# Block buffer placement, reload order and temporary reuse in the seven-product (Winograd-form) query and gate projection loop

A Trainium2 kernel in raw Bass, reviewed for correctness before it was run.

## The reference

~~~python
import jax, jax.numpy as jnp
from jax import lax
import numpy as np
D_MODEL = 2048
BATCH = 1
SEQ = 128
DEPTH = 1
DEC_BATCH = 1
DEC_SEQ = 512
PAST_LEN = 256
GRID_W = 64
N_HEADS = 16
N_KV_HEADS = 4
HEAD_DIM = 128
Q_GROUP = N_HEADS // N_KV_HEADS
ATTN_WIDTH = N_HEADS * HEAD_DIM
KV_WIDTH = N_KV_HEADS * HEAD_DIM
WINDOW = 128
BLOCK = 128
CONV_WIDTH = D_MODEL // 2
CONV_KERNEL = 31
N_EXPERTS = 16
D_EXPERT = D_MODEL // 2
EC_FACTOR = 2
ROPE_BASE = 10000.0
EPS = 1e-6
N_MOD = 6
NEG = -1e30
SPLITS = (2 * CONV_WIDTH,
          2 * CONV_WIDTH + ATTN_WIDTH,
          2 * CONV_WIDTH + ATTN_WIDTH + KV_WIDTH,
          2 * CONV_WIDTH + ATTN_WIDTH + 2 * KV_WIDTH,
          2 * CONV_WIDTH + ATTN_WIDTH + 2 * KV_WIDTH + D_MODEL)
IN_COLS = 2 * CONV_WIDTH + ATTN_WIDTH + 2 * KV_WIDTH + 2 * D_MODEL
kernel_name = "hybrid_diffusion_conformer_swa_ec_step"
def rmsnorm(x, g):
    xf = x.astype(jnp.float32)
    y = xf * lax.rsqrt(jnp.mean(xf * xf, axis=-1, keepdims=True) + EPS)
    return y.astype(x.dtype) * g
def modulate_params(cond, w_ada, b_ada):
    m = jax.nn.silu(cond) @ w_ada + b_ada
    return jnp.split(m[:, None, :], N_MOD, axis=-1)
def rope_2d(x):
    n = x.shape[1]
    rows = n // GRID_W
    row = jnp.broadcast_to(jnp.arange(rows)[:, None], (rows, GRID_W)).reshape(-1).astype(jnp.float32)
    col = jnp.broadcast_to(jnp.arange(GRID_W)[None, :], (rows, GRID_W)).reshape(-1).astype(jnp.float32)
    half = HEAD_DIM // 2
    quarter = half // 2
    inv = ROPE_BASE ** (-jnp.arange(quarter, dtype=jnp.float32) / quarter)
    def rot(xh, pos):
        ang = pos[:, None] * inv[None, :]
        cos = jnp.cos(ang)[None, :, None, :]
        sin = jnp.sin(ang)[None, :, None, :]
        x1 = xh[..., :quarter].astype(jnp.float32)
        x2 = xh[..., quarter:].astype(jnp.float32)
        return jnp.concatenate([x1 * cos - x2 * sin, x1 * sin + x2 * cos], axis=-1)
    out = jnp.concatenate([rot(x[..., :half], row), rot(x[..., half:], col)], axis=-1)
    return out.astype(x.dtype)
def conformer_conv(u, w_dw, b_dw, ln_g, ln_b, w_pw2):
    a, gt = jnp.split(u, 2, axis=-1)
    z = a * jax.nn.sigmoid(gt)
    pad = CONV_KERNEL // 2
    z = lax.conv_general_dilated(z, w_dw[:, None, :], window_strides=(1,),
                                 padding=[(pad, pad)],
                                 dimension_numbers=('NWC', 'WIO', 'NWC'),
                                 feature_group_count=CONV_WIDTH) + b_dw
    zf = z.astype(jnp.float32)
    mu = jnp.mean(zf, axis=-1, keepdims=True)
    var = jnp.mean(jnp.square(zf - mu), axis=-1, keepdims=True)
    z = ((zf - mu) * lax.rsqrt(var + EPS)).astype(z.dtype) * ln_g + ln_b
    return jax.nn.silu(z) @ w_pw2
def sink_softmax_av(sc, vals, sink):
    sk = sink.astype(jnp.float32).reshape(N_KV_HEADS, Q_GROUP)[None, :, :, None, None]
    m = jnp.maximum(jnp.max(sc, axis=-1, keepdims=True), sk)
    p = jnp.exp(sc - m)
    den = jnp.sum(p, axis=-1, keepdims=True) + jnp.exp(sk - m)
    w = (p / den).astype(vals.dtype)
    return jnp.einsum('bkgqs,bskd->bqkgd', w, vals)
def context_attention(q, k, v, sink):
    b, s = q.shape[:2]
    nb = s // BLOCK
    scale = HEAD_DIM ** -0.5
    qb = q.reshape(b, nb, BLOCK, N_KV_HEADS, Q_GROUP, HEAD_DIM).transpose(1, 0, 2, 3, 4, 5)
    def one(qblk):
        sc = jnp.einsum('bqkgd,bskd->bkgqs', qblk, k).astype(jnp.float32) * scale
        return sink_softmax_av(sc, v, sink)
    out = lax.map(one, qb)
    return out.transpose(1, 0, 2, 3, 4, 5).reshape(b, s, ATTN_WIDTH)
def latent_attention(q, k, v, ck, cv, sink):
    b, n = q.shape[:2]
    nb = n // BLOCK
    span = BLOCK + 2 * WINDOW
    scale = HEAD_DIM ** -0.5
    kp = jnp.pad(k, ((0, 0), (WINDOW, WINDOW), (0, 0), (0, 0)))
    vp = jnp.pad(v, ((0, 0), (WINDOW, WINDOW), (0, 0), (0, 0)))
    qb = q.reshape(b, nb, BLOCK, N_KV_HEADS, Q_GROUP, HEAD_DIM).transpose(1, 0, 2, 3, 4, 5)
    def one(args):
        j, qblk = args
        start = j * BLOCK
        kw = lax.dynamic_slice_in_dim(kp, start, span, axis=1)
        vw = lax.dynamic_slice_in_dim(vp, start, span, axis=1)
        qpos = start + jnp.arange(BLOCK)
        kpos = start - WINDOW + jnp.arange(span)
        valid = (jnp.abs(qpos[:, None] - kpos[None, :]) <= WINDOW) & (kpos >= 0)[None, :] & (kpos < n)[None, :]
        s_loc = jnp.einsum('bqkgd,bskd->bkgqs', qblk, kw).astype(jnp.float32) * scale
        s_loc = jnp.where(valid[None, None, None], s_loc, NEG)
        s_ctx = jnp.einsum('bqkgd,bskd->bkgqs', qblk, ck).astype(jnp.float32) * scale
        sc = jnp.concatenate([s_loc, s_ctx], axis=-1)
        vals = jnp.concatenate([vw, cv], axis=1)
        return sink_softmax_av(sc, vals, sink)
    out = lax.map(one, (jnp.arange(nb), qb))
    return out.transpose(1, 0, 2, 3, 4, 5).reshape(b, n, ATTN_WIDTH)
def expert_choice_ffn(h, w_r, b_r, w_g, w_u, w_d):
    shp = h.shape
    xt = h.reshape(-1, D_MODEL)
    n = xt.shape[0]
    cap = EC_FACTOR * n // N_EXPERTS
    logits = (xt @ w_r).astype(jnp.float32) + b_r.astype(jnp.float32)
    aff = jax.nn.softmax(logits, axis=-1)
    gate, idx = lax.top_k(aff.T, cap)
    xe = xt[idx]
    hid = jax.nn.silu(jnp.einsum('ecd,edf->ecf', xe, w_g)) * jnp.einsum('ecd,edf->ecf', xe, w_u)
    ye = jnp.einsum('ecf,efd->ecd', hid, w_d) * gate[..., None].astype(xe.dtype)
    out = jnp.zeros_like(xt).at[idx.reshape(-1)].add(ye.reshape(-1, D_MODEL))
    return out.reshape(shp)
def trunk_layer(x, mod, n1g, w_in, conv_dw, conv_dw_b, conv_ln_g, conv_ln_b, w_conv_out,
                sink, w_attn_out, w_out, n2g, w_router, b_router, w_eg, w_eu, w_ed,
                ctx_k=None, ctx_v=None):
    sh1, sc1, g1, sh2, sc2, g2 = mod
    b, n, _ = x.shape
    h = rmsnorm(x, n1g) * (1 + sc1) + sh1
    u = h @ w_in
    glu_in, q, k, v, ga, gb = jnp.split(u, SPLITS, axis=-1)
    conv_out = conformer_conv(glu_in, conv_dw, conv_dw_b, conv_ln_g, conv_ln_b, w_conv_out)
    q = q.reshape(b, n, N_HEADS, HEAD_DIM)
    k = k.reshape(b, n, N_KV_HEADS, HEAD_DIM)
    v = v.reshape(b, n, N_KV_HEADS, HEAD_DIM)
    if ctx_k is None:
        att = context_attention(q, k, v, sink)
    else:
        att = latent_attention(rope_2d(q), rope_2d(k), v, ctx_k, ctx_v, sink)
    attn_out = att @ w_attn_out
    mixed = (jax.nn.sigmoid(ga) * conv_out + jax.nn.sigmoid(gb) * attn_out) @ w_out
    x = x + g1 * mixed
    h2 = rmsnorm(x, n2g) * (1 + sc2) + sh2
    x = x + g2 * expert_choice_ffn(h2, w_router, b_router, w_eg, w_eu, w_ed)
    return x, k, v
def setup_inputs(seed: int = 0) -> dict:
    key = jax.random.key(seed)
    ks = jax.random.split(key, 32)
    f32 = jnp.float32
    nrm = lambda k, shp, s: jax.random.normal(k, shp, f32) * s
    D = D_MODEL
    return {
        "x_prompt": nrm(ks[0], (BATCH, SEQ, D), 1.0),
        "x_sample": nrm(ks[1], (DEC_BATCH, DEC_SEQ, D), 1.0),
        "c": nrm(ks[2], (DEC_BATCH, D), 1.0),
        "cache_k": nrm(ks[3], (DEC_BATCH, DEPTH, PAST_LEN, N_KV_HEADS, HEAD_DIM), 1.0),
        "cache_v": nrm(ks[4], (DEC_BATCH, DEPTH, PAST_LEN, N_KV_HEADS, HEAD_DIM), 1.0),
        "c_ctx": nrm(ks[5], (D,), 1.0),
        "w_ada": nrm(ks[6], (DEPTH, D, N_MOD * D), 0.5 * D ** -0.5),
        "b_ada": nrm(ks[7], (DEPTH, N_MOD * D), 0.01),
        "norm1_g": 1.0 + nrm(ks[8], (DEPTH, D), 0.01),
        "w_in": nrm(ks[9], (DEPTH, D, IN_COLS), D ** -0.5),
        "conv_dw": nrm(ks[10], (DEPTH, CONV_KERNEL, CONV_WIDTH), CONV_KERNEL ** -0.5),
        "conv_dw_b": nrm(ks[11], (DEPTH, CONV_WIDTH), 0.01),
        "conv_ln_g": 1.0 + nrm(ks[12], (DEPTH, CONV_WIDTH), 0.01),
        "conv_ln_b": nrm(ks[13], (DEPTH, CONV_WIDTH), 0.01),
        "w_conv_out": nrm(ks[14], (DEPTH, CONV_WIDTH, D), CONV_WIDTH ** -0.5),
        "attn_sink": nrm(ks[15], (DEPTH, N_HEADS), 0.5),
        "w_attn_out": nrm(ks[16], (DEPTH, ATTN_WIDTH, D), ATTN_WIDTH ** -0.5),
        "w_out": nrm(ks[17], (DEPTH, D, D), D ** -0.5),
        "norm2_g": 1.0 + nrm(ks[18], (DEPTH, D), 0.01),
        "w_router": nrm(ks[19], (DEPTH, D, N_EXPERTS), D ** -0.5),
        "b_router": nrm(ks[20], (DEPTH, N_EXPERTS), 0.01),
        "w_exp_gate": nrm(ks[21], (DEPTH, N_EXPERTS, D, D_EXPERT), D ** -0.5),
        "w_exp_up": nrm(ks[22], (DEPTH, N_EXPERTS, D, D_EXPERT), D ** -0.5),
        "w_exp_down": nrm(ks[23], (DEPTH, N_EXPERTS, D_EXPERT, D), D_EXPERT ** -0.5),
        "final_norm_g": 1.0 + nrm(ks[24], (D,), 0.01),
    }
def reference(x_prompt, x_sample, c, cache_k, cache_v, c_ctx, w_ada, b_ada, norm1_g, w_in,
              conv_dw, conv_dw_b, conv_ln_g, conv_ln_b, w_conv_out, attn_sink, w_attn_out,
              w_out, norm2_g, w_router, b_router, w_exp_gate, w_exp_up, w_exp_down,
              final_norm_g):
    xp = x_prompt
    xs = x_sample
    new_k = []
    new_v = []
    for l in range(DEPTH):
        lp = (norm1_g[l], w_in[l], conv_dw[l], conv_dw_b[l], conv_ln_g[l], conv_ln_b[l],
              w_conv_out[l], attn_sink[l], w_attn_out[l], w_out[l], norm2_g[l],
              w_router[l], b_router[l], w_exp_gate[l], w_exp_up[l], w_exp_down[l])
        mod_ctx = modulate_params(c_ctx[None, :], w_ada[l], b_ada[l])
        mod_lat = modulate_params(c, w_ada[l], b_ada[l])
        xp, k_ctx, v_ctx = trunk_layer(xp, mod_ctx, *lp)
        new_k.append(k_ctx)
        new_v.append(v_ctx)
        xs, _, _ = trunk_layer(xs, mod_lat, *lp, ctx_k=cache_k[:, l], ctx_v=cache_v[:, l])
    state_k = jnp.stack(new_k, axis=1)
    state_v = jnp.stack(new_v, axis=1)
    y_prompt = rmsnorm(xp, final_norm_g)
    y_sample = rmsnorm(xs, final_norm_g)
    return (y_prompt, y_sample, state_k, state_v)
_drawn_inputs = setup_inputs
def setup_inputs(seed=0):
    import zlib
    import numpy as np
    out = dict(_drawn_inputs(seed))
    spreads = {}
    factors = {'cache_k': 6.151,
     'cache_v': 5.115,
     'b_ada': 4.327,
     'norm1_g': 5.971,
     'conv_dw_b': 8.0,
     'conv_ln_g': 8.0,
     'conv_ln_b': 8.0,
     'attn_sink': 8.0,
     'norm2_g': 8.0,
     'b_router': 8.0,
     'final_norm_g': 5.661}
    for name, (base, spread) in spreads.items():
        noise = np.random.default_rng([zlib.crc32(name.encode()), seed]).standard_normal(out[name].shape)
        drawn = base * np.exp(spread * noise) if base else spread * noise
        out[name] = __import__('jax').numpy.asarray(drawn.astype(out[name].dtype))
    for name, factor in factors.items():
        out[name] = (out[name] * factor).astype(out[name].dtype)
    return out
~~~

## The kernel before

This version passed the check below.

Parts that the change does not touch are left out, as marked.

~~~python
import concourse.bass as bass
from concourse import mybir
from concourse.alu_op_type import AluOpType as ALU
F32 = mybir.dt.float32
F32R = mybir.dt.float32r
U32 = mybir.dt.uint32
ACT = mybir.ActivationFunctionType
AX = mybir.AxisListType.X
ds = bass.ds
D = 2048
KT = D // 128
NL = 512
NC = 128
N = NL + NC
PAST = 256
NH, NKV, HD = 16, 4, 128
GROUP = NH // NKV
CW = D // 2
CT = CW // 128
TAPS = 31
PAD = TAPS // 2
NE = 16
FT = (D // 2) // 128
CAPL, CAPC = 2 * NL // NE, 2 * NC // NE
CAP = CAPL + CAPC
EPS = 1e-6
SCALE = HD ** -0.5
NEG = -1e30
HALF = N // 2
ZW = PAD + NL + 2 * PAD + NC + PAD
CO = ZW - 2 * PAD
UNIT = 2048
RAW, SPL = 4, 2
A1, QN, GN, SN, TN, CN, ON = 2 * KT, 24, 16, 32, 16, 8, 16
ADA = 6 * KT
U = 4
US = 8
G_Q = A1 - 2
LAG = 4
G_S = A1 + 2
KH = KT // 2
PAIRS = (QN + GN - NKV) // 2
PLAIN = NKV // 2
FAST = PAIRS - PLAIN
FIRST = 4 * PLAIN
MM_ALL = FIRST + 7 * FAST
SKIP = QN + GN - NKV
G_T = G_S + 3 * SN
G_C = G_T + TN
G_O = G_C + CN
G_E = G_O + ON
CREDIT = SPL
CONDW = 62
SLOTS = CAP
PIECES = 2 * KT + 2 * FT
EU = PIECES // 2
ERING = 12
LEAD = ERING - 2
AHEAD = 3
ROW = D + 16
TURNS = 6
# ... lines 62 to 68 left out
def build(nc, a, out):
    def sem(name):
        return nc.alloc_semaphore(name)
# ... lines 72 to 93 left out
    SMALL = o
# ... lines 95 to 151 left out
    blocks, o = at("blocks", [128, 4, KH * 128], F32, o)
    blk = [blocks[:, place, :] for place in (0, 2, 3, 1)]
    bhi, o = at("bhi", [128, 3, KH * 128], F32R, o)
    blo, o = at("blo", [128, 2, KH * 128], F32R, o)
# ... lines 156 to 164 left out
    t3hi, o = at("t3hi", [128, KH, HALF], F32R, o)
    stmp, o = at("stmp", [128, KH * 128], F32, o)
    hls, _ = at("hls", [128, KT, N], F32, X0 + KT * N * 4)
    assert o <= Z0
# ... lines 169 to 235 left out
    pu = nc.alloc_psum_tensor("pu", [128, 4, 512], F32)
    ps = nc.alloc_psum_tensor("ps", [128, 2, 512], F32)
    pt = nc.alloc_psum_tensor("pt", [128, 2, 512], F32)
    def dr(name, shape):
        return nc.dram_tensor(name, shape, F32).ap()
# ... lines 241 to 244 left out
    b12_d = nc.dram_tensor("kept_block", [2, 128, KH, HALF], F32R).ap()
# ... lines 246 to 295 left out
    sq_mm, rstd_stored = sem("sq_mm"), sem("rstd_stored")
    lgt_made = sem("lgt_made")
    rt_pe, rt_vec, rt_act = sem("rt_pe"), sem("rt_vec"), sem("rt_act")
    ex_hi, ex_lo, ex_mm = sem("ex_hi"), sem("ex_lo"), sem("ex_mm")
    xe_loaded, xe_made = sem("xe_loaded"), sem("xe_made")
    psu_mm, psu_hi, psu_lo = sem("psu_mm"), sem("psu_hi"), sem("psu_lo")
    hid_silu, hid_done = sem("hid_silu"), sem("hid_done")
    y_made, y_free, y_added = sem("y_made"), sem("y_free"), sem("y_added")
    y_last, fin_scaledp = sem("y_last"), sem("fin_scaledp")
    hot_made, last_mm, last_sum, fin_sqv = attn_lo, post_tr, mix_lo, ln_lo
    last_hi, last_lo = attn_hi, h_lo
    st_mm, sp_hi, sp_lo = sem("st_mm"), sem("sp_hi"), sem("sp_lo")
    s_made, e1_made, combined = sem("s_made"), sem("e1_made"), sem("combined")
    t_made, t_hi, t_lo = sem("t_made"), sem("t_hi"), sem("t_lo")
    kept, zrow_stored, zt_loaded = sem("kept"), [sem("zrow_stored0"), sem("zrow_stored1")], sem("zt_loaded")
    blk_loaded, b12_loaded = slot_loaded[4:8], kept
    fin_tr, fin_act, fin_vec, fin_c = st_mm, sp_hi, sp_lo, combined
    fin_scaled, fin_sq, fin_root = s_made, e1_made, t_hi
    fin_stored = sem("fin_stored")
    passed = sem("passed")
    SEGS = [(0, 0, 0, HALF), (HALF, 1, 0, NL - HALF), (NL, 1, NL - HALF, HALF)]
    def used_slot(n):
        return 16 if n < 4 else 16 * PAIRS if n < 8 else 0
    def base_landed(q):
        return (slot_loaded[10], 32 * NE + 16) if q == 4 else (raw_loaded[q], 16 * ((G_E + RAW - 1 - q) // RAW) + 16)
    def att_steps():
        return [(h, j) for h in range(GROUP) for j in range(NL // 128 + 1)]
    STEPS = att_steps()
    NS = len(STEPS)
    CUT = [min(3 * k, NS) for k in range(US + 1)]
    ON_MM = CREDIT + QN + GN + SN + TN + 2 * CN
    ROLE = (0, 0, None, 2, 1, 3, 0)
    def place(v, role):
        return 3 if role == 3 else (0, 2, 1)[((0, 2, 1).index(role) + v) % 3]
    def home(v, n):
        return place(v, ROLE[n])
    def product(v, n):
        return FIRST + 7 * v + n
    def half(form, hi):
        return {"B11": (hhi if hi else hlo)[:, 0:KH, 0:HALF], "B21": (hhi if hi else hlo)[:, KH:KT, 0:HALF],
                "B12": (hhi if hi else hlo)[:, 0:KH, HALF:N], "B22": (hhi if hi else hlo)[:, KH:KT, HALF:N],
                "T1": (t1hi if hi else t1lo)[:, :, :], "T2": (t2hi if hi else t2lo)[:, :, :],
                "T3": (t3hi if hi else t3lo)[:, :, :], "T4": (hhi if hi else hlo)[:, 0:KH, HALF:N]}[form]
    def made(form, k):
        if form[0] == "B":
            return half(form, False)[:, k, :].bitcast(F32)
        return {"T1": t1s, "T2": t2s, "T3": t3s, "T4": hls[:, 0:KH, HALF:N]}[form][:, k, :]
    def banks(v):
        return (pu[:, 3, 0:HALF], ps[:, 0, 0:HALF], ps[:, 1, 0:HALF]) if v % 2 else tuple(
            pu[:, c, 0:HALF] for c in range(3))
    def keys_of(j):
        lo, hi = max(0, j - 1), min(NL // 128, j + 2)
        return lo, hi
    def sync_program(sp):
        def load(src, slot, use, first=False):
            if not first:
                sp.wait_ge(raw_freed[slot], 2 * use)
            sp.dma_start(raw[:, slot, :], src).then_inc(raw_loaded[slot], 16)
        sp.dma_start(cond[:, :, :], a["cond"]).then_inc(cond_loaded, 16)
        for c in range(4):
            sp.dma_start(xin[:, 4 * c:4 * c + 4, :], a["x"][:, 4 * c:4 * c + 4, :]).then_inc(slot_loaded[c], 16)
        for d in range(2):
            sp.dma_start(wfirst[:, d, :], a["w_in"][d]).then_inc(first_loaded[d], 16)
        for j in range(A1):
            load(a["w_ada"][ada_of(j)], *ada_use(j), first=j < RAW)
        for d in (2, 3):
            load(a["w_in"][d], *raw_use(G_Q, 1, U, 0, d))
        def load_block(u, b, at_):
            d, h = NKV + 2 * u + b // 2, b % 2
            sp.dma_start(blk[at_], a["w_in"][d][:, KH * 128 * h:KH * 128 * h + KH * 128]).then_inc(blk_loaded[at_], 16)
        sp.wait_ge(h_lo, KT)
        for u in range(PLAIN + 1):
            for n, b in enumerate((0, 2, 1, 3)):
                if u:
                    sp.wait_ge(sp_lo, 4 * (u - 1) + n + 1)
                load_block(u, b, b)
        for v in range(1, FAST):
            sp.wait_ge(sp_lo, product(v - 1, 3) + 1)
            load_block(PLAIN + v, 0, place(v, 0))
            sp.wait_ge(sp_lo, product(v - 1, 4) + 1)
            sp.wait_ge(s_made, 4 * v)
            load_block(PLAIN + v, 2, place(v, 2))
            sp.wait_ge(sp_lo, product(v - 1, 5) + 1)
            load_block(PLAIN + v, 3, 3)
            sp.wait_ge(sp_lo, product(v - 1, 6) + 1)
            load_block(PLAIN + v, 1, place(v, 1))
        sp.wait_ge(st_mm, product(FAST - 1, 2) + 1)
        for i in range(SN // US):
            for k in range(US):
                slot, use = raw_use(G_S, 3, US, i, k)
                load(a["w_in"][i * US + (QN + GN + k)], slot, use)
                for b in range(2):
                    at_ = G_S + 3 * k + 1 + b
                    if i == 0 and k == 0 and b == 1:
                        sp.wait_ge(st_mm, product(FAST - 1, 3) + 1)
                    load(a["w_ada"][i * (2 * US) + (A1 + 2 * k + b)], at_ % RAW, at_ // RAW + i * (3 * US // RAW))
        for name, first, n in (("w_attn_out", G_T, TN), ("w_conv_out", G_C, CN), ("w_out", G_O, ON)):
            with sp.Fori(0, n // U) as i:
                for k in range(U):
                    load(a[name][i * U + k], *raw_use(first, 1, U, i, k))
        def expert_unit(e, j):
            sp.dma_start(ering[:, (j + LEAD) % ERING, :],
                         a["w_experts"][e * EU + j]).then_inc(slot_loaded[(j + LEAD) % ERING], 16)
        for j in range(EU):
            if j < ERING - LEAD:
                sp.wait_ge(raw_freed[j], 2 * ((G_E + RAW - 1 - j) // RAW))
            if j == ERING - LEAD:
                sp.wait_ge(dense_mm, ON_MM + ON)
            if j == ERING:
                sp.wait_ge(xe_loaded, 16)
            if j >= ERING:
                sp.wait_ge(ex_lo, j - ERING + 1)
            expert_unit(0, j)
        with sp.Fori(1, NE) as e:
            for j in range(EU):
                sp.wait_ge(ex_lo, e * EU + (j - ERING + 1))
# ... lines 412 to 430 left out
    def pool_program(pool):
# ... lines 432 to 450 left out
        def rotate(n, dst, state=None, stored=0):
            pool.wait_ge(rope_b, n + 1)
            if state is None or stored:
                pool.wait_ge(rope_stored, stored)
            settle()
# ... lines 456 to 463 left out
        for n in range(NKV):
            store_v(n)
        for n, src in enumerate((hhi, hlo)):
            pool.dma_start(b12_d[n], src[:, 0:KH, HALF:N]).then_inc(kept, 16)
        for n in range(NKV):
            rotate(n, kT_d[n], out["k"][n], 32 * n)
# ... lines 470 to 514 left out
        for m in range(CT):
            if m == CT - 1:
                pool.wait_ge(st_mm, product(FAST - 1, 4) + 1)
                pool.wait_ge(sp_lo, product(FAST - 1, 5) + 1)
                pool.wait_ge(s_made, 4 * FAST)
                load_keys(0)
                load_values(0)
                pool.wait_ge(st_mm, product(FAST - 1, 5) + 1)
                pool.dma_start(mask[:, :], a["mask"]).then_inc(tabs_loaded, 16)
                for n, dst in enumerate((hhi, hlo)):
# ... lines 525 to 618 left out
    FIN = ((0, 1), (1, 5))
    LAST_LO = KT
    SQ_ACT = ((1, 0), (1, 1), (0, 0), (1, 2), (0, 1), (1, 3), (0, 2), (1, 4))
    RV_RSTD = 7
    RV_LOGITS = 11
    RV_AFF = 14
    RV_TOP = RV_AFF + 3 * (CAPL // 8) - 1 + 3 * (CAPC // 8) - 1 + 2
    RV_END = RV_TOP + 2
    def tensor_program(pe):
# ... lines 628 to 653 left out
        def dense_start(d, p, i=0, body=0):
            pe.wait_ge(hi_ready, d + 1)
            pe.wait_ge(lo_ready, d + 1)
            pe.wait_ge(psum_free[p % 2], i * (body // 2) + (p // 2 + 1))
        def mean_over_channels(src, dst, width, signal):
            for c in range(2):
                last = nc.tensor.matmul(dst[:, c, 0:width], ones[:, :], src[:, c * width:(c + 1) * width],
                                        start=True, stop=True)
            last.then_inc(signal, 1)
# ... lines 663 to 713 left out
        def half_product(g, out, form, first):
# ... lines 715 to 722 left out
            return last
        for u in range(PLAIN):
            for n, b in enumerate((0, 2, 1, 3)):
                g, p = 4 * u + n, b // 2
# ... lines 727 to 731 left out
                pe.wait_ge(sp_hi, g + 1)
                pe.wait_ge(sp_lo, g + 1)
                for c in range(2):
                    last = half_product(g, pu[:, 2 * p + c, 0:HALF], f"B{b % 2 + 1}{c + 1}", n < 2)
# ... lines 736 to 739 left out
        for v in range(FAST):
            a_, b_, c_ = banks(v)
            def step(n, out, form, first):
                g = product(v, n)
                pe.wait_ge(sp_hi, g + 1)
                pe.wait_ge(sp_lo, g + 1)
                half_product(g, out, form, first).then_inc(st_mm, 1)
            if v < 2:
                pe.wait_ge(rope_b, 2 * PLAIN - 1 + v)
            elif v - 2 < NH // 2:
                pe.wait_ge(rope_b, NKV + 2 * (v - 2) + 1)
# ... lines 751 to 758 left out
            if v == 0:
                pe.wait_ge(rope_b, 2 * PLAIN)
            step(2, c_, "T1", True)
            pe.wait_ge(combined, 5 * v + 1)
# ... lines 763 to 867 left out
        D_T = QN + GN + SN
# ... lines 869 to 1019 left out
    def scalar_program(act):
# ... lines 1021 to 1056 left out
        modulated_hi(KT - 1)
        def ahead(i, k, body, first, stride, d0, count, nxt):
            if isinstance(i, int) and i * body + k + 2 >= count:
                if nxt is None:
                    return None
                m = i * body + k + 2 - count
                return (*raw_use(nxt, 1, U, 0, m), d0 + count + m)
            return (*raw_use(first, stride, body, i, k + 2), i * body + (d0 + k + 2))
        scalar_program.ahead = ahead
        def v_out(d):
            act.wait_ge(dense_mm, d + 1 + CREDIT)
            if d:
                act.wait_ge(v_tr, d)
                act.wait_ge(vx_stored, 16 * d)
            nc.scalar.copy(vst[:, :].rearrange("p (c n) -> p c n", c=2),
                           pu[:, 2 * (d % 2):2 * (d % 2) + 2, 0:HALF]).then_inc(v_read, 1)
            act.wait_ge(v_read, d + 1)
            act.sem_inc(psum_free[d % 2], 1)
        def v_tokens(n):
            act.wait_ge(v_tr, n + 1)
            if n:
                act.wait_ge(v_stored, 16 * n)
            nc.scalar.copy(vtk[:, 0:640], pt[:, :, :].rearrange("p b n -> p (b n)")[:, 0:640]).then_inc(v_tok, 1)
        def block_hi(g, b, pair):
            act.wait_ge(blk_loaded[b], 16 * (pair + 1))
            if g >= 3:
                act.wait_ge(st_mm, g - 2)
            nc.scalar.copy(bhi[:, g % 3, :], blk[b]).then_inc(sp_hi, 1)
        def plain_hi(g):
            block_hi(g, (0, 2, 1, 3)[g % 4], g // 4)
        def sum_hi(v, n):
            g, src = product(v, n), stmp[:, :] if n == 2 else blk[home(v, n)]
            act.wait_ge(s_made, 4 * v + {1: 3, 2: 1, 3: 2, 6: 4}[n])
            act.wait_ge(st_mm, g - 2)
            nc.scalar.copy(bhi[:, g % 3, :], src).then_inc(sp_hi, 1)
        FORMS = ("T1", "T3", "T2", "T4")
        def form_hi(form, k):
            act.wait_ge(t_made, KH * FORMS.index(form) + k + 1)
            nc.scalar.copy(half(form, True)[:, k, :], made(form, k)).then_inc(t_hi, 1)
        def forms_hi(k):
            form_hi("T3", k)
            form_hi("T2", k)
        def fourth_hi(k):
            form_hi("T4", k)
        def first_sum(v):
            act.wait_ge(st_mm, product(v, 0) + 1)
            if v:
                act.wait_ge(combined, 5 * (v - 1) + 4)
            else:
                act.wait_ge(v_stored, 16 * NKV)
                act.wait_ge(vx_stored, 16 * NKV)
            nc.scalar.copy(e1[:, :], banks(v)[0]).then_inc(e1_made, 1)
        def sigmoid(m):
            v = NH // 2 + m
            act.wait_ge(rope_out, NKV + NH + 1)
            act.wait_ge(rope_stored, 16 * (2 * NKV + NH))
            if m:
                act.wait_ge(glu_z, m)
            act.wait_ge(combined, 5 * v + 5)
            nc.scalar.activation(gsig[:, 0:HALF], banks(v)[0], ACT.Sigmoid)
            nc.scalar.activation(gsig[:, HALF:N], u2[:, :], ACT.Sigmoid).then_inc(glu_sig, 1)
        split_hi(*raw_use(G_Q, 1, U, 0, 2), 2, 0)
        v_out(0)
# ... lines 1120 to 1136 left out
        plain_hi(3)
        forms_hi(2)
        forms_hi(3)
        plain_hi(4)
        forms_hi(4)
        forms_hi(5)
        plain_hi(5)
        forms_hi(6)
        forms_hi(7)
        plain_hi(6)
        plain_hi(7)
        fourth_hi(0)
        fourth_hi(1)
        block_hi(product(0, 0), 0, PLAIN)
        fourth_hi(2)
        for v in range(FAST):
            sum_hi(v, 1)
            if v == 0:
                fourth_hi(3)
            sum_hi(v, 2)
            first_sum(v)
            if v > NH // 2:
                sigmoid(v - 1 - NH // 2)
            sum_hi(v, 3)
            if v == 0:
                fourth_hi(4)
                fourth_hi(5)
            block_hi(product(v, 4), place(v, 1), PLAIN + v)
            if v == 0:
                fourth_hi(6)
                fourth_hi(7)
            block_hi(product(v, 5), 3, PLAIN + v)
            sum_hi(v, 6)
            if v + 1 < FAST:
                block_hi(product(v + 1, 0), place(v + 1, 0), PLAIN + v + 1)
        act.wait_ge(st_mm, product(FAST - 1, 1) + 1)
        split_hi(*raw_use(G_S, 3, US, 0, 0), QN + GN, 0)
        sigmoid(CT - 1)
        def softmax(i, n):
            h, j = STEPS[n]
            lo, hi = keys_of(j)
            w = 128 * (hi - lo)
            act.wait_ge(att_nm, i * NS + (n + 1))
            head = ds(i * GROUP + h, 1)
            if j < 4:
                nc.scalar.activation(pe_[:, 0:w], sm[:, 0:w], ACT.Exp, bias=nm[:, 0:1], scale=SCALE,
                                     accum_out=dn[:, 0:1])
                nc.scalar.activation(dn[:, 1:2], sinks[:, head], ACT.Exp, bias=nm[:, 0:1])
                nc.scalar.activation(pe_[:, w:w + PAST], ps[:, 1, 0:PAST], ACT.Exp, bias=nm[:, 0:1], scale=SCALE,
                                     accum_out=dn[:, 2:3]).then_inc(att_exp, 1)
            else:
                nc.scalar.activation(pe_[:, 0:NC], ps[:, 0, 0:NC], ACT.Exp, bias=nm[:, 0:1], scale=SCALE,
                                     accum_out=dn[:, 0:1])
                nc.scalar.activation(dn[:, 1:2], sinks[:, head], ACT.Exp, bias=nm[:, 0:1]).then_inc(att_exp, 1)
        def turned(i, n):
            h, j = STEPS[n]
            lo, hi = keys_of(j)
            w = 128 * (hi - lo + 2) if j < 4 else 128
            act.wait_ge(att_tr, i * NS + (n + 1) + 1)
            last = nc.scalar.copy(pt_sb[:, 0:min(w, 512)], pt[:, 0, 0:min(w, 512)])
            if w > 512:
                last = nc.scalar.copy(pt_sb[:, 512:w], ps[:, 1, 0:w - 512])
            last.then_inc(att_pt, 1)
# ... lines 1200 to 1205 left out
        def stage_s(i):
# ... lines 1207 to 1209 left out
            for k in range(US):
# ... lines 1211 to 1215 left out
                for x in range(parts):
# ... lines 1217 to 1236 left out
                    if steps and n + 1 < NS:
                        softmax(i, n + 1)
                    if x == parts - 1 and (i < SN // US - 1 or k < US - 1):
                        next_unit(k)
        for i in range(SN // US):
            stage_s(i)
        D_T = QN + GN + SN
# ... lines 1244 to 1333 left out
        def expert(e, following):
            for j in range(EU):
                if j in (7, 15):
                    silu(e, j // 8)
                if j == 16:
                    turned_hi(hthi[:, 4:8, :], TURNS * e + 5, 1)
                if following or j + AHEAD < EU:
                    act.wait_ge(ex_mm, e * EU + (j + 1))
                    unit_hi(e, j + AHEAD)
# ... lines 1343 to 1377 left out
    def d_done(d):
        D_C = QN + GN + SN + TN
# ... lines 1380 to 1387 left out
    LN_R = 1 + CT + 2
    LN_RSTD = LN_R + 4
    ln_sum2 = sem("ln_sum2")
    def vector_program(vec):
# ... lines 1392 to 1396 left out
        def split_lo(slot, use, d, dk):
            vec.wait_ge(hi_ready, d + 1)
            nc.vector.tensor_tensor(wlo[:, dk, :], raw[:, slot, :], whi[:, dk, :].bitcast(F32),
                                    ALU.subtract).then_inc(lo_ready, 1)
            vec.wait_ge(lo_ready, d + 1)
            vec.sem_inc(raw_freed[slot], 1)
# ... lines 1403 to 1435 left out
        def first_lo(d):
            vec.wait_ge(hi_ready, d + 1)
            nc.vector.tensor_tensor(wlo[:, d, :], wfirst[:, d, :], whi[:, d, :].bitcast(F32),
                                    ALU.subtract).then_inc(lo_ready, 1)
        first_lo(0)
        vec.wait_ge(norm_mm, 2)
        link(nc.vector.tensor_copy(rstd[:, :].rearrange(c2, c=2), ps[:, :, 0:HALF]))
        first_lo(1)
        vec.wait_ge(small_loaded, 16 * 5)
        nc.vector.tensor_scalar(negsink[:, :], sinks[:, :], -1.0, None, ALU.mult)
        for kt in range(KT):
            link(nc.vector.tensor_tensor(xin[:, kt, :], xin[:, kt, :], rstd[:, :], ALU.mult))
            add_bias(kt + 1, slice(kt, kt + KT + 1, KT), pt[:, kt % 2, :], 2)
            vec.wait_ge(mod_ready, kt + 1)
            link(nc.vector.scalar_tensor_tensor(out=gsc[:, kt, :], in0=mod[:, KT + kt, :], scalar=1.0,
                                                in1=norms[:, 0, kt, :], op0=ALU.add, op1=ALU.mult))
            nc.vector.tensor_scalar(xin[:, kt, 0:NL], xin[:, kt, 0:NL], gsc[:, kt, 0:1], mod[:, kt, 0:1],
                                    ALU.mult, ALU.add)
            nc.vector.tensor_scalar(xin[:, kt, NL:N], xin[:, kt, NL:N], gsc[:, kt, 1:2], mod[:, kt, 1:2],
                                    ALU.mult, ALU.add).then_inc(xn_ready, 1)
            vec.wait_ge(h_hi, kt + 1)
            nc.vector.tensor_tensor(hlo[:, kt, :], xin[:, kt, :], hhi[:, kt, :].bitcast(F32),
                                    ALU.subtract).then_inc(h_lo, 1)
        def lower(g, src):
            if g >= 2:
                vec.wait_ge(st_mm, g - 1)
            vec.wait_ge(sp_hi, g + 1)
            nc.vector.tensor_tensor(blo[:, g % 2, :], src, bhi[:, g % 3, :].bitcast(F32), ALU.subtract).then_inc(sp_lo, 1)
        def plain_lo(g):
            lower(g, blk[(0, 2, 1, 3)[g % 4]])
        def fast_lo(v, n):
            lower(product(v, n), stmp[:, :] if n == 2 else blk[home(v, n)])
        def form_sum(form, k, terms):
            dst, n = made(form, k), len(terms)
            in0 = terms[0]
            for x, (op, in1) in enumerate(terms[1:]):
                ins = nc.vector.tensor_tensor(dst, in0, in1, op)
                in0 = dst
                if x + 2 < n:
                    link(ins)
            ins.then_inc(t_made, 1)
        def form_lo(form, k, n):
            vec.wait_ge(t_hi, n + 1)
            nc.vector.tensor_tensor(half(form, False)[:, k, :], made(form, k), half(form, True)[:, k, :].bitcast(F32),
                                    ALU.subtract).then_inc(t_lo, 1)
        def hi_of(form, k):
            return half(form, True)[:, k, :].bitcast(F32)
        def first_form(k):
            form_sum("T1", k, [hi_of("B12", k), (ALU.subtract, hi_of("B11", k)), (ALU.add, made("B12", k)),
                               (ALU.subtract, made("B11", k))])
        def third_form(k):
            form_sum("T3", k, [hi_of("B22", k), (ALU.subtract, hi_of("B12", k)), (ALU.add, made("B22", k)),
                               (ALU.subtract, made("B12", k))])
        def second_form(k):
            vec.wait_ge(t_made, KH + k + 1)
            form_sum("T2", k, [made("T3", k), (ALU.add, hi_of("B11", k)), (ALU.add, made("B11", k))])
        def second_lo(k):
            form_lo("T3", k, KH + 2 * k)
            form_lo("T2", k, KH + 2 * k + 1)
        def fourth_form(k):
            form_sum("T4", k, [hi_of("B21", k), (ALU.subtract, hi_of("T2", k)), (ALU.add, made("B21", k)),
                               (ALU.subtract, half("T2", False)[:, k, :].bitcast(F32))])
        def forms_2(k):
            if k + 1 < KH:
                second_form(k + 1)
            second_lo(k)
        def form_4(k):
            if k + 1 < KH:
                fourth_form(k + 1)
            form_lo("T4", k, 3 * KH + k)
        def turn_start(n, parts):
            vec.wait_ge(rope_out, n + 1)
            for c0, c1, src in parts:
                nc.vector.tensor_tensor(ra[:, c0:c1], src, cost[:, c0:c1], ALU.mult).then_inc(passed, 1)
            for c0, c1, src in parts:
                last = nc.vector.tensor_tensor(rb[:, c0:c1], src, sint[:, c0:c1], ALU.mult)
            last.then_inc(rope_b, 1)
        def turn_end(n):
            vec.wait_ge(rope_swapped, n * 64 + 64)
            vec.wait_ge(rope_b, n + 1)
            nc.vector.tensor_tensor(rbs[:, :], ra[:, :], rbs[:, :], ALU.add).then_inc(rope_out, 1)
        def plain_turn(n):
            vec.wait_ge(st_mm, 4 * (n // 2) + 3 + n % 2)
            p = n % 2
            turn_start(n, [(HALF * c, HALF * c + HALF, pu[:, 2 * p + c, 0:HALF]) for c in range(2)])
        def sums_first(v):
            u, a21 = PLAIN + v, place(v, 2)
            vec.wait_ge(blk_loaded[a21], 16 * (u + 1))
            vec.wait_ge(blk_loaded[3], 16 * (u + 1))
            if v == 0:
                vec.wait_ge(dense_mm, NKV + CREDIT)
            nc.vector.tensor_tensor(stmp[:, :], blk[a21], blk[3], ALU.add).then_inc(s_made, 1)
        def sums_next(v):
            a11, a21 = place(v, 0), place(v, 2)
            vec.wait_ge(s_made, 4 * v + 1)
            vec.wait_ge(blk_loaded[a11], 16 * (PLAIN + v + 1))
            nc.vector.tensor_tensor(blk[a21], blk[a11], blk[a21], ALU.subtract).then_inc(s_made, 1)
            fast_lo(v, 0)
            vec.wait_ge(s_made, 4 * v + 2)
            nc.vector.tensor_tensor(blk[a11], stmp[:, :], blk[a11], ALU.subtract).then_inc(s_made, 1)
        def sums_last(v):
            a11, a12 = place(v, 0), place(v, 1)
            vec.wait_ge(sp_lo, product(v, 1) + 1)
            vec.wait_ge(s_made, 4 * v + 3)
            vec.wait_ge(blk_loaded[a12], 16 * (PLAIN + v + 1))
            nc.vector.tensor_tensor(blk[a11], blk[a12], blk[a11], ALU.subtract).then_inc(s_made, 1)
        def combine(v, n, out, in0, in1, step):
            vec.wait_ge(st_mm, product(v, step) + 1)
            nc.vector.tensor_tensor(out, in0, in1, ALU.add).then_inc(combined, 1)
        def second_ready(v):
            combine(v, 4, u2[:, :], u2[:, :], banks(v)[2], 6)
        def first_turn(v):
            vec.wait_ge(combined, 5 * v + 5)
            turn_start(NKV + 2 * v, [(0, HALF, banks(v)[0]), (HALF, N, u2[:, :])])
        def glu_row(m):
            vec.wait_ge(glu_sig, m + 1)
            vec.wait_ge(combined, 5 * (NH // 2 + m) + 5)
            if m >= 2:
                vec.wait_ge(zrow_stored[m % 2], 16 * (m // 2))
            nc.vector.tensor_tensor(zrow[:, m % 2, :], c2b[:, :], gsig[:, :], ALU.mult).then_inc(glu_z, 1)
        split_lo(*raw_use(G_Q, 1, U, 0, 2), 2, 0)
        split_lo(*raw_use(G_Q, 1, U, 0, 3), 3, 1)
        vec.sem_inc(lo_ready, SKIP)
        first_form(0)
        for k in range(KH):
            if k + 1 < KH:
                first_form(k + 1)
            form_lo("T1", k, k)
        for k in range(KH):
            third_form(k)
            if k == 3:
                plain_lo(0)
            if k == 6:
                plain_lo(1)
        vec.wait_ge(dense_mm, NKV + CREDIT)
        second_form(0)
        forms_2(0)
# ... lines 1573 to 1590 left out
        vec.wait_ge(kept, 32)
        vec.wait_ge(st_mm, 4 * PLAIN - 2)
        fourth_form(0)
        form_4(0)
# ... lines 1595 to 1600 left out
        for v in range(FAST):
# ... lines 1602 to 1642 left out
            fast_lo(v, 5)
            vec.wait_ge(s_made, 4 * v + 4)
            fast_lo(v, 6)
            if v + 1 < FAST:
# ... lines 1647 to 1652 left out
            if turns:
                turn_end(NKV + 2 * before + 1)
        vec.wait_ge(st_mm, product(FAST - 1, 3) + 1)
        split_lo(*raw_use(G_S, 3, US, 0, 0), QN + GN, 0)
        second_ready(FAST - 1)
# ... lines 1658 to 1720 left out
        def stage_s(i):
# ... lines 1722 to 1724 left out
            for k in range(US):
                steps = list(range(CUT[k], CUT[k + 1]))
                parts = max(1, len(steps))
                for x in range(parts):
                    if steps and (i == 0 or steps[x]):
                        maxima(i, steps[x])
                        normalise(i, steps[x])
# ... lines 1732 to 1748 left out
                    elif i == 0 and k == 2:
                        if x == 0:
                            conv(i, 1, 1, 2)
                        else:
                            conv(i, 2, x - 1, 2)
                    elif i or k:
                        conv(i, k, x, parts)
            first = i * (2 * US) + A1
# ... lines 1757 to 1762 left out
        D_T = QN + GN + SN
        for m in range(KT):
# ... lines 1765 to 1768 left out
            nc.vector.tensor_tensor(hlo[:, m, :], att8[:, m % 8, :], hhi[:, m, :].bitcast(F32),
                                    ALU.subtract).then_inc(attn_lo, 1)
        vec.wait_ge(mod_ready, KT + SN // US)
        nc.vector.tensor_scalar(ghalf[:, :, :], mod[:, 2 * KT:3 * KT, :], 0.5, None, ALU.mult)
        link(nc.vector.scalar_tensor_tensor(out=gsc[:, :, :], in0=mod[:, 4 * KT:5 * KT, :], scalar=1.0,
                                            in1=norms[:, 1, :, :], op0=ALU.add, op1=ALU.mult))
        for r, src in enumerate((mod[:, 3 * KT:4 * KT, :], gsc[:, :, :], mod[:, 5 * KT:6 * KT, :])):
            last = nc.vector.tensor_copy(stage[:, r, :, :], src.rearrange("p k s -> p s k"))
        last.then_inc(stage_made, 1)
        def finish_split(t, base_d, first, n_next, n):
# ... lines 1779 to 1793 left out
        def ln_centre():
# ... lines 1795 to 1797 left out
            for m in range(CT):
                ln(nc.vector.tensor_tensor(zt[:, m, 0:CO], zt[:, m, 0:CO], ls2[:, 0:CO], ALU.subtract))
            for m in range(CT):
                vec.wait_ge(ln_sq, m + 1)
# ... lines 1802 to 1822 left out
        def ln_low():
            for m in range(CT):
                vec.wait_ge(ln_hi, m + 1)
                row = lt2 if m % 2 else lt1
                nc.vector.tensor_tensor(alo[:, m, :], row[:, 0:N], ahi[:, m, :].bitcast(F32),
                                        ALU.subtract).then_inc(ln_lo, 1)
        vec.wait_ge(attn_lo, KT)
        for t in range(TN):
# ... lines 1831 to 1849 left out
        for m in range(KT):
# ... lines 1851 to 1863 left out
            vec.wait_ge(mix_hi, m + 1)
            nc.vector.tensor_tensor(hlo[:, m, :], row, hhi[:, m, :].bitcast(F32), ALU.subtract).then_inc(mix_lo, 1)
            if m % 2:
                finish_split(m // 2, D_T + TN, G_C, G_O, CN)
# ... lines 1868 to 1950 left out
        rt(nc.vector.tensor_reduce(sm5b[:, :], lg5[:, :, :], AX, ALU.max))
        rt(nc.vector.tensor_tensor(lg5[:, :, :], lg5[:, :, :], sm5b[:, :].unsqueeze(2).to_broadcast(b5), ALU.subtract))
        assert rv[0] == RV_LOGITS
        vec.wait_ge(rt_act, 2)
# ... lines 1955 to 1958 left out
        vec.wait_ge(rt_pe, 2)
        for src, w0, w1, s0, cap in ((ps[0:16, 0, :], 0, NL, 0, CAPL), (ps[0:16, 1, 0:NC], NL, N, CAPL, CAPC)):
            for r in range(cap // 8):
                s8 = slice(s0 + 8 * r, s0 + 8 * r + 8)
                rt(nc.vector.max(vals[:, s8], src))
                rt(nc.vector.max_index(idxu[:, s8], vals[:, s8], src))
                if r + 1 < cap // 8:
                    rt(nc.vector.match_replace(work[:, w0:w1], vals[:, s8], src, -1.0))
                src = work[:, w0:w1]
        rt(nc.vector.tensor_copy(idxf[:, 0:CAPL], idxu[:, 0:CAPL]))
        rt(nc.vector.tensor_scalar(idxf[:, CAPL:SLOTS], idxu[:, CAPL:SLOTS], float(NL), None, ALU.add))
# ... lines 1970 to 1988 left out
        def unit_lo(e, j):
            vec.wait_ge(ex_hi, e * EU + (j + 1))
            slot = (j + LEAD) % ERING
            nc.vector.tensor_tensor(elo[:, j % AHEAD, :], ering[:, slot, :], ehi[:, j % AHEAD, :].bitcast(F32),
                                    ALU.subtract).then_inc(ex_lo, 1)
        def turned_lo(dst, hi, turn, bank):
            vec.wait_ge(psu_hi, turn + 1)
            nc.vector.tensor_tensor(dst, ps[:, bank, 0:4 * SLOTS].rearrange("p (k s) -> p k s", k=4), hi.bitcast(F32),
                                    ALU.subtract).then_inc(psu_lo, 1)
        def modulate(e, g):
            vec.wait_ge(xe_loaded, 16 * (e + 1) if isinstance(e, int) else e * 16 + 16)
# ... lines 2000 to 2022 left out
        def expert(e, following):
            for j in range(EU):
                if j in (7, 15):
                    gated(e, j // 8)
                if j == 16:
                    turned_lo(htlo[:, 4:8, :], hthi[:, 4:8, :], TURNS * e + 5, 1)
                if following or j + AHEAD < EU:
                    unit_lo(e, j + AHEAD)
                if j == 10:
# ... lines 2032 to 2080 left out
        for c in range(2):
            vec.wait_ge(last_hi, KT + c + 1)
            nc.vector.tensor_tensor(ylo[:, c, :], ysl[:, 1024 + 512 * c:1536 + 512 * c], yhi[:, c, :].bitcast(F32),
                                    ALU.subtract).then_inc(last_lo, 1)
        for q in range(4):
            last_added(q)
# ... lines 2087 to 2185 left out
def kernel(**inputs):
# ... lines 2187 to 2192 left out
    for name, v in host.items():
        arrays[f"in_{name}"] = v
        args[name] = nc.dram_tensor(f"in_{name}", v.shape, F32, kind="ExternalInput").ap()
    outs = {"y": (KT, 128, N), "k": (NKV, 128, NC), "v": (NKV, 128, NC)}
    oaps = {n: nc.dram_tensor(f"out_{n}", s, F32, kind="ExternalOutput").ap() for n, s in outs.items()}
# ... lines 2198 to 2205 left out
~~~

## The change

The fast loop needs four weight blocks and four block sums per unit. The fourth sum used to be written over the A11 block, so that buffer stayed busy until the last product. The change puts the fourth sum in `stmp`, whose first sum is finished by then. A11 and A21 then keep fixed places, A12 and A22 swap places on every unit, and each block of the next unit can be loaded one step earlier.

~~~diff
--- before.py
+++ after.py
@@ -323,11 +323,11 @@
     STEPS = att_steps()
     NS = len(STEPS)
     CUT = [min(3 * k, NS) for k in range(US + 1)]
     ON_MM = CREDIT + QN + GN + SN + TN + 2 * CN
-    ROLE = (0, 0, None, 2, 1, 3, 0)
+    ROLE = (0, 0, None, 2, 1, 3, None)
     def place(v, role):
-        return 3 if role == 3 else (0, 2, 1)[((0, 2, 1).index(role) + v) % 3]
+        return role if role % 2 == 0 or v % 2 == 0 else 4 - role
     def home(v, n):
         return place(v, ROLE[n])
     def product(v, n):
         return FIRST + 7 * v + n
@@ -369,16 +369,15 @@
                 if u:
                     sp.wait_ge(sp_lo, 4 * (u - 1) + n + 1)
                 load_block(u, b, b)
         for v in range(1, FAST):
+            sp.wait_ge(s_made, 4 * v)
+            load_block(PLAIN + v, 0, place(v, 0))
             sp.wait_ge(sp_lo, product(v - 1, 3) + 1)
-            load_block(PLAIN + v, 0, place(v, 0))
+            load_block(PLAIN + v, 2, place(v, 2))
             sp.wait_ge(sp_lo, product(v - 1, 4) + 1)
-            sp.wait_ge(s_made, 4 * v)
-            load_block(PLAIN + v, 2, place(v, 2))
+            load_block(PLAIN + v, 3, place(v, 3))
             sp.wait_ge(sp_lo, product(v - 1, 5) + 1)
-            load_block(PLAIN + v, 3, 3)
-            sp.wait_ge(sp_lo, product(v - 1, 6) + 1)
             load_block(PLAIN + v, 1, place(v, 1))
         sp.wait_ge(st_mm, product(FAST - 1, 2) + 1)
         for i in range(SN // US):
             for k in range(US):
@@ -1084,9 +1083,9 @@
             nc.scalar.copy(bhi[:, g % 3, :], blk[b]).then_inc(sp_hi, 1)
         def plain_hi(g):
             block_hi(g, (0, 2, 1, 3)[g % 4], g // 4)
         def sum_hi(v, n):
-            g, src = product(v, n), stmp[:, :] if n == 2 else blk[home(v, n)]
+            g, src = product(v, n), stmp[:, :] if n in (2, 6) else blk[home(v, n)]
             act.wait_ge(s_made, 4 * v + {1: 3, 2: 1, 3: 2, 6: 4}[n])
             act.wait_ge(st_mm, g - 2)
             nc.scalar.copy(bhi[:, g % 3, :], src).then_inc(sp_hi, 1)
         FORMS = ("T1", "T3", "T2", "T4")
@@ -1164,9 +1163,9 @@
             block_hi(product(v, 4), place(v, 1), PLAIN + v)
             if v == 0:
                 fourth_hi(6)
                 fourth_hi(7)
-            block_hi(product(v, 5), 3, PLAIN + v)
+            block_hi(product(v, 5), place(v, 3), PLAIN + v)
             sum_hi(v, 6)
             if v + 1 < FAST:
                 block_hi(product(v + 1, 0), place(v + 1, 0), PLAIN + v + 1)
         act.wait_ge(st_mm, product(FAST - 1, 1) + 1)
@@ -1463,9 +1462,9 @@
             nc.vector.tensor_tensor(blo[:, g % 2, :], src, bhi[:, g % 3, :].bitcast(F32), ALU.subtract).then_inc(sp_lo, 1)
         def plain_lo(g):
             lower(g, blk[(0, 2, 1, 3)[g % 4]])
         def fast_lo(v, n):
-            lower(product(v, n), stmp[:, :] if n == 2 else blk[home(v, n)])
+            lower(product(v, n), stmp[:, :] if n in (2, 6) else blk[home(v, n)])
         def form_sum(form, k, terms):
             dst, n = made(form, k), len(terms)
             in0 = terms[0]
             for x, (op, in1) in enumerate(terms[1:]):
@@ -1518,14 +1517,14 @@
             vec.wait_ge(st_mm, 4 * (n // 2) + 3 + n % 2)
             p = n % 2
             turn_start(n, [(HALF * c, HALF * c + HALF, pu[:, 2 * p + c, 0:HALF]) for c in range(2)])
         def sums_first(v):
-            u, a21 = PLAIN + v, place(v, 2)
+            u, a21, a22 = PLAIN + v, place(v, 2), place(v, 3)
             vec.wait_ge(blk_loaded[a21], 16 * (u + 1))
-            vec.wait_ge(blk_loaded[3], 16 * (u + 1))
+            vec.wait_ge(blk_loaded[a22], 16 * (u + 1))
             if v == 0:
                 vec.wait_ge(dense_mm, NKV + CREDIT)
-            nc.vector.tensor_tensor(stmp[:, :], blk[a21], blk[3], ALU.add).then_inc(s_made, 1)
+            nc.vector.tensor_tensor(stmp[:, :], blk[a21], blk[a22], ALU.add).then_inc(s_made, 1)
         def sums_next(v):
             a11, a21 = place(v, 0), place(v, 2)
             vec.wait_ge(s_made, 4 * v + 1)
             vec.wait_ge(blk_loaded[a11], 16 * (PLAIN + v + 1))
@@ -1534,12 +1533,12 @@
             vec.wait_ge(s_made, 4 * v + 2)
             nc.vector.tensor_tensor(blk[a11], stmp[:, :], blk[a11], ALU.subtract).then_inc(s_made, 1)
         def sums_last(v):
             a11, a12 = place(v, 0), place(v, 1)
-            vec.wait_ge(sp_lo, product(v, 1) + 1)
+            vec.wait_ge(sp_lo, product(v, 2) + 1)
             vec.wait_ge(s_made, 4 * v + 3)
             vec.wait_ge(blk_loaded[a12], 16 * (PLAIN + v + 1))
-            nc.vector.tensor_tensor(blk[a11], blk[a12], blk[a11], ALU.subtract).then_inc(s_made, 1)
+            nc.vector.tensor_tensor(stmp[:, :], blk[a12], blk[a11], ALU.subtract).then_inc(s_made, 1)
         def combine(v, n, out, in0, in1, step):
             vec.wait_ge(st_mm, product(v, step) + 1)
             nc.vector.tensor_tensor(out, in0, in1, ALU.add).then_inc(combined, 1)
         def second_ready(v):
~~~

## The check

The check is the build for the chip, then a run in the instruction-level simulator with its race detector on. The run must end, and the outputs must be finite and agree with the reference within bounds. The ways it can end:

A. it passes
B. a data race: two accesses to the same memory (SBUF, PSUM or DRAM) that nothing orders, a PSUM bank conflict among them
C. a semaphore race: a wait that different increments can meet, or an increment or clear that is not ordered with a wait and can change what the wait sees
D. deadlock or hang: instructions wait on each other for ever, whether the build finds the cycle, the simulator stops, or the run times out
E. NaN or inf turns up in an output or on the way
F. wrong values: finite, but they differ from the reference by more than the check allows
G. a read of memory that was never written or still holds another tile's data, or an access out of bounds
H. the build refuses the kernel: no space, an operand or instruction that the hardware rules do not allow, or a check of the builder such as low-precision accumulation
I. the chip stops the program with an error

## The review, before the run

**Placement.** `place(v, role)` now gives 0 and 2 for A11 and A21. A12/A22 sit at 1/3 for even v and at 3/1 for odd v. At v=0 this matches the initial `load_block(u, b, b)`. Every place still gets one load per unit, 18 in all, so `blk_loaded[...] >= 16 * (PLAIN + v + 1)` and `used_slot` still hold. The literal 3 became `place(v, 3)` in `block_hi` and `sums_first`. `fast_lo(v, 5)` reaches it through `ROLE[5]`. `home(v, 6)` would now fail on None, but both visible callers divert n=6 to `stmp`.

**Reloads against the last readers of unit v-1.**
- A11 at place 0 waits `s_made >= 4v`. That is `sums_last(v-1)`, which itself waits `sp_lo >= product(v-1, 2) + 1`. So the low halves 0 to 2 are done, and through `sp_hi` the scalar copies are done too. Product 6 no longer reads place 0. Safe.
- A21 at place 2 waits for low half 3, the last reader of the second sum. Safe.
- A22 goes where A12 was. Its readers are low half 4 and `sums_last`, and both have been waited for. Safe.
- A12 goes where A22 was, after low half 5; `sums_first(v-1)` is long done. Safe.

**stmp within a unit.** The first sum is read by `sums_next`, by `sum_hi(v, 2)` and by `fast_lo(v, 2)`. `sums_last` overwrites it after `s_made >= 4v+3` and `sp_lo >= product(v, 2) + 1`. `lower` waits `sp_hi >= g+1`, so the scalar read is covered as well. `sum_hi(v, 6)` and `fast_lo(v, 6)` both follow `s_made >= 4v+4`.

**stmp across units.** `sums_first(v+1)` cannot precede `fast_lo(v, 5)`, because the old A22 load waited for that low half. The visible text has only a wait between `fast_lo(v, 5)` and `fast_lo(v, 6)`, so the overwrite follows the last read on Vector. The scalar read is covered by `sp_hi`. A same-engine write after a read without its own wait already passed in `sums_next`, where `fast_lo(v, 0)` reads `blk[a11]` just before it is overwritten.

**stmp after the loop.** It now lives until low half 119, while sync loads `raw` from product 2 of the last unit and scalar writes `whi` slot 0. The address arithmetic is hidden.
- The v=0 wait on `dense_mm` before `stmp` is first written points to an overlay on `whi`/`wlo`, not on `raw`.
- An order of raw, whi, wlo fits every visible wait. Raw slots 2 and 3 fall on T1/T2, slot 0 on T3, `whi[0]` on T2 and `wlo[0]` on `t3hi`. `stmp` then falls in `wlo[1]`.
- `wlo` is written by Vector after `fast_lo(15, 6)`. A later `whi[1]` write would be ordered too, because `sigmoid(CT - 1)` waits for `second_ready(15)`, which waits for product 6.

**Tail on the pool queue.** Keys and values load after low half 5, product 4 and `s_made >= 64`. At v=15 A12 and A22 have swapped buffers, but both are free under those same waits. The old code kept place 0 busy until product 6, so the key load cannot cover it.

**Deadlock.** Sync needs `sums_last(v-1)` before it loads A11 of unit v. That sum needs A12 of v-1, which was issued earlier. The hidden point is where `sums_last(v)` is called. If it stood between `fast_lo(v, 1)` and `fast_lo(v, 2)`, the new wait would stop Vector for ever. The new load order puts `s_made >= 4v` ahead of low half 3, which suggests the call sits after low half 2. In the old order A12 also arrived last, which favours a late call. This is the place that deserves the least trust.

**Numerics.** The fourth sum is the same subtraction with the same operands. PSUM banks, T forms and the `bhi`/`blo` rotation are unchanged, and no byte is read before it is written.

Chances: A 86%, B 5%, C 1%, D 5%, E 0.5%, F 1%, G 0.5%, H 0.5%, I 0.5%.

Forecast: A.

## The result

The version failed with a data race.

~~~text
RaceCondition: Single-core race (core 0)
WRITE(stmp_119) without proper synchronization with prior op READ(stmp_119) which is DVE instruction #289, but this WRITE is only synchronized with DVE instructions through #284.
Prior Instruction I-20234 : DVE TensorTensor wait:S[sp_hi]>=15 out=[dt.float32r@blo_109_set:[[2048, 128], [1, 1024]]] in=[dt.float32@stmp_119_set:[[1024, 128], [1, 1024]], dt.float32@bhi_108_set+2048:[[3072, 128], [1, 1024]]] op=AluOpType.subtract  update:S[sp_lo]++1
Current Instruction I-20237 : DVE TensorTensor wait:S[slot_loaded5]>=64 out=[dt.float32@stmp_119_set:[[1024, 128], [1, 1024]]] in=[dt.float32@blocks_107_set+3072:[[4096, 128], [1, 1024]], dt.float32@blocks_107_set+2048:[[4096, 128], [1, 1024]]] op=AluOpType.add  update:S[s_made]++1
~~~

## The repair

A later version passed the same check. Against the failing version:

~~~diff
--- before.py
+++ after.py
@@ -1517,18 +1517,20 @@
             vec.wait_ge(st_mm, 4 * (n // 2) + 3 + n % 2)
             p = n % 2
             turn_start(n, [(HALF * c, HALF * c + HALF, pu[:, 2 * p + c, 0:HALF]) for c in range(2)])
         def sums_first(v):
             u, a21, a22 = PLAIN + v, place(v, 2), place(v, 3)
             vec.wait_ge(blk_loaded[a21], 16 * (u + 1))
             vec.wait_ge(blk_loaded[a22], 16 * (u + 1))
             if v == 0:
                 vec.wait_ge(dense_mm, NKV + CREDIT)
+            else:
+                vec.wait_ge(sp_lo, product(v - 1, 6) + 1)
             nc.vector.tensor_tensor(stmp[:, :], blk[a21], blk[a22], ALU.add).then_inc(s_made, 1)
         def sums_next(v):
             a11, a21 = place(v, 0), place(v, 2)
             vec.wait_ge(s_made, 4 * v + 1)
             vec.wait_ge(blk_loaded[a11], 16 * (PLAIN + v + 1))
             nc.vector.tensor_tensor(blk[a21], blk[a11], blk[a21], ALU.subtract).then_inc(s_made, 1)
             fast_lo(v, 0)
             vec.wait_ge(s_made, 4 * v + 2)
             nc.vector.tensor_tensor(blk[a11], stmp[:, :], blk[a11], ALU.subtract).then_inc(s_made, 1)
~~~

## Why

**The fault.** The change gives `stmp` a second life in each unit. `sums_last` now writes the fourth sum there, and `fast_lo(v, 6)` reads it through `stmp[:, :] if n in (2, 6)`. The next unit's `sums_first` overwrites `stmp`, but its waits were not extended to that new last reader.

**Which instructions the tool names.** `PLAIN` is 2, so `FIRST` is 8 and `product(0, 6)` is 14.
- The prior instruction waits `sp_hi` >= 15, which is `g + 1` for g = 14. Its `bhi` offset of 2048 is slot 14 % 3 = 2. It is `fast_lo(0, 6)` reading `stmp`.
- The current instruction waits `slot_loaded5` >= 64. `blk_loaded` is `slot_loaded[4:8]`, so this is `blk_loaded[1]`. `place(1, 3)` is 1 and 16 * (3 + 1) is 64. It is `sums_first(1)` writing `stmp`.

Both are on Vector, and the read comes first in its stream. The objection is that nothing makes the write wait until the read has completed.

**What the write is ordered behind.**
- Its A21 load was issued after `sp_lo` >= `product(0, 3) + 1` = 12.
- Its A22 load was issued after `sp_lo` >= `product(0, 4) + 1` = 13.
- `lower` for g = 14 had waited `st_mm` >= 13. Product 12 on the tensor engine had itself waited `sp_lo` >= 13.

So the printed waits cover low halves through product 12. The read in question signals `sp_lo` = 15. That agrees with "only synchronized with DVE instructions through #284" against a read at #289. That #284 is low half 4 is not shown.

**Why the earlier version passed.** There the last `stmp` low-half read was n = 2, and product 6 was read from a block buffer. `sums_first` waited for a load that sync issued after `product(v - 1, 5) + 1`, well past n = 2. Keeping that later wait would not have saved the new version. It gives 14 for this unit, and the new reader needs 15.

**The repair.** The only changed lines are `else:` and `vec.wait_ge(sp_lo, product(v - 1, 6) + 1)`. For v = 1 this waits for 15, the increment that `fast_lo(0, 6)` makes on completion. The scalar engine's read in `sum_hi` is covered too, because `lower` waits `sp_hi` >= g + 1 first. This is a true ordering on the reader's own completion, so it cures the fault rather than hiding it. It holds for v = 1 to 15; v = 0 has no earlier fast unit. The repaired version passed, so the placement, reload order and `stmp` overlay needed no further change to pass.

**What stays open.** `sums_next` overwrites `blk[a11]` right after `fast_lo(v, 0)` reads it, and the only wait between the two is for an `s_made` increment made before that read. It passed in both passing versions. One visible difference is that its write also takes `blk[a11]` as an input. The evidence does not say whether that is why the detector accepted it.

## On a chip

Harm on a chip is not shown. The Trainium skill's PSUM page calls the VectorE queue strict FIFO, and its "VectorE: DVE Perf Modes" page reports stale data measured between two instructions for a same-engine read after a write; it gives no measurement of a write in one instruction after a read in an earlier one, as here. If the later write did overtake the read, the low half of the fourth sum would be wrong without any error.

## The review in hindsight

The review reached the right pair of accesses and then closed it wrongly. It wrote "so the overwrite follows the last read on Vector" and took position in one engine's stream as ordering.

It supported this with "A same-engine write after a read without its own wait already passed in `sums_next`". That was one accepted instance, whose write also reads the buffer, stretched into a general rule.

The sentence about the old A22 load fixes only where the call stands in code order. In the changed version that load waits for low half 4, as the review's own reload section says. Even low half 5 would leave low half 6 uncovered.

The code held the counter-evidence. `sums_last` waits `sp_lo` before its write, and its sum follows low halves that are read on the same Vector engine. The change itself moved that wait from `product(v, 1)` to `product(v, 2)` when the target became `stmp`. The matching question for `sums_first` was which wait reaches `product(v - 1, 6) + 1`. Counting the printed waits for v = 1 gives 13 against the 15 needed. B was given 5% and A 86%.

## What to carry to other kernels

When a temporary gains a later reader, find every instruction that overwrites it, on the next trip as well, and compare the highest semaphore value its waits imply with the value the new last reader signals. In manually synchronised code under this race detector, being earlier in the same engine's stream did not order this read before the later write. One accepted same-engine pair is not a rule; see whether the code elsewhere waits on its own engine's semaphore before reusing a buffer.
